# A change to a kernel

A Trainium2 kernel in raw Bass. Each change is traced through the code before it is run; then its result is given, and at the end why.

## The inputs

From the reference program:

~~~python
D_MODEL = 2048
BATCH = 1
SEQ = 512
DEPTH = 1
MIX_W = D_MODEL
POOL_W = MIX_W // 4
POOL_WINDOWS = (2, 4, 8, 16)
POOL_GROUP = POOL_W // len(POOL_WINDOWS)
GLA_W = MIX_W // 4
GLA_HEADS = 4
GLA_DV = GLA_W // GLA_HEADS
GLA_DK = GLA_DV // 2
GLA_RANK = 16
GLA_GATE_NORM = 16.0
GLA_CHUNK = 64
NSA_W = MIX_W // 2
NSA_HEAD_DIM = 64
NSA_HEADS = NSA_W // NSA_HEAD_DIM
NSA_GROUPS = 4
NSA_KV_W = NSA_GROUPS * NSA_HEAD_DIM
CMP_BLOCK = 32
CMP_STRIDE = 16
CMP_HIDDEN = 256
SLC_BLOCK = 64
N_SELECT = 16
WINDOW = 512
NSA_QBLOCK = 32
FORCE_BONUS = 100.0
FFN_HIDDEN = -(-8 * D_MODEL // (3 * 256)) * 256
EPS = 1e-6
IN_SIZES = (
    POOL_W,
    GLA_HEADS * GLA_DK,
    GLA_HEADS * GLA_DK,
    GLA_W,
    GLA_W,
    GLA_RANK,
    NSA_W,
    NSA_KV_W, NSA_KV_W,
    NSA_KV_W, NSA_KV_W,
    NSA_KV_W, NSA_KV_W,
    NSA_HEADS * 3,
)
IN_W = sum(IN_SIZES)
kernel_name = 'hybrid_pool_gla_nsa_block'
_drawn_inputs = setup_inputs
def setup_inputs(seed: int = 0) -> dict:
    key = jax.random.key(seed)
    ks = jax.random.split(key, 20)
    f32 = jnp.float32
    nrm = lambda k, shape, scale: jax.random.normal(k, shape, f32) * scale
    L, D = DEPTH, D_MODEL
    return {
        'x': nrm(ks[0], (BATCH, SEQ, D), 1.0),
        'c': nrm(ks[1], (BATCH, D), 1.0),
        'norm_mix_gain': 1.0 + nrm(ks[2], (L, D), 0.05),
        'norm_ffn_gain': 1.0 + nrm(ks[3], (L, D), 0.05),
        'w_mod': nrm(ks[4], (L, D, 6 * D), 0.5 * D ** -0.5),
        'b_mod': nrm(ks[5], (L, 6 * D), 0.02),
        'w_in': nrm(ks[6], (L, D, IN_W), D ** -0.5),
        'w_out': nrm(ks[7], (L, MIX_W, D), MIX_W ** -0.5),
        'pool_w': nrm(ks[8], (L, len(POOL_WINDOWS), POOL_GROUP, POOL_GROUP), POOL_GROUP ** -0.5),
        'pool_scale': 1.0 + nrm(ks[9], (L, POOL_W), 0.1),
        'gla_w_gk_up': nrm(ks[10], (L, GLA_RANK, GLA_HEADS * GLA_DK), GLA_RANK ** -0.5),
        'gla_b_gk': nrm(ks[11], (L, GLA_HEADS * GLA_DK), 0.02),
        'gla_norm_gain': 1.0 + nrm(ks[12], (L, GLA_DV), 0.05),
        'nsa_q_gain': 1.0 + nrm(ks[13], (L, NSA_HEAD_DIM), 0.05),
        'nsa_k_gain': 1.0 + nrm(ks[14], (L, 3, NSA_HEAD_DIM), 0.05),
        'nsa_cmp_pos': nrm(ks[15], (L, 2, CMP_BLOCK, NSA_HEAD_DIM), 0.02),
        'nsa_cmp_w1': nrm(ks[16], (L, 2, CMP_BLOCK * NSA_HEAD_DIM, CMP_HIDDEN), (CMP_BLOCK * NSA_HEAD_DIM) ** -0.5),
        'nsa_cmp_w2': nrm(ks[17], (L, 2, CMP_HIDDEN, NSA_HEAD_DIM), CMP_HIDDEN ** -0.5),
        'w_ffn_in': nrm(ks[18], (L, D, 2 * FFN_HIDDEN), D ** -0.5),
        'w_ffn_out': nrm(ks[19], (L, FFN_HIDDEN, D), FFN_HIDDEN ** -0.5),
    }
def setup_inputs(seed=0):
    import zlib
    import numpy as np
    out = dict(_drawn_inputs(seed))
    spreads = {}
    factors = {'norm_mix_gain': 4.135,
     'norm_ffn_gain': 3.877,
     'pool_scale': 4.072,
     'gla_w_gk_up': 3.573,
     'gla_b_gk': 38.889,
     'gla_norm_gain': 8.0,
     'nsa_q_gain': 8.0,
     'nsa_k_gain': 8.0,
     'nsa_cmp_pos': 34.26}
    for name, (base, spread) in spreads.items():
        noise = np.random.default_rng([zlib.crc32(name.encode()), seed]).standard_normal(out[name].shape)
        drawn = base * np.exp(spread * noise) if base else spread * noise
        out[name] = jnp.asarray(drawn.astype(out[name].dtype))
    for name, factor in factors.items():
        out[name] = (out[name] * factor).astype(out[name].dtype)
    return out
~~~

## The kernel

This version passes the check below. Parts that the changes do not touch are left out, as marked.

~~~python
from contextlib import ExitStack
import numpy as np
import concourse.bass as bass
from concourse import mybir
P = 128
D = 2048
S = 512
T = S // P
KD = D // P
U = 512
FFN = -(-8 * D // (3 * 256)) * 256
FG = FFN // (4 * P)
H, G, DH = 16, 4, 64
R = H // G
NCMP = 32
CST = 16
LH = 4
LEVELS = (64, 32, 16, 8, 4, 2, 1)
POOL_WINDOWS = (2, 4, 8, 16)
EPS = 1e-6
FAR = 1e30
UNITS_IN = 16 + 4 + 8 * KD
UNITS_OUT = 4 * KD
UNITS_FFN = 2 * KD + 16
UNITS = UNITS_IN + UNITS_OUT + FG * UNITS_FFN
RAW = 8
SPLIT = 4
V_C, V_GMIX, V_GFFN, V_B, V_GKB, V_PSC, V_SLOPE, V_POS, V_END = 0, 16, 32, 48, 144, 146, 150, 166, 198
M_SHA, M_SCA, M_GA, M_SCF, M_SHF, M_GF = 0, 16, 32, 48, 64, 80
R_QG, R_KG, R_GLA, R_END = 0, 64, 256, 384
F32, F32R, U32 = mybir.dt.float32, mybir.dt.float32r, mybir.dt.uint32
ALU = mybir.AluOpType
ACT = mybir.ActivationFunctionType
AX = mybir.AxisListType
class Chain:
    def __init__(self, eng, sem):
        self.eng, self.sem, self.n, self.off = eng, sem, 0, 0
    def __call__(self, ins):
        self.n += 1
        ins.then_inc(self.sem, 1)
        self.eng.wait_ge(self.sem, self.off + self.n)
    def enter(self, i, per):
        self.start, self.per, self.off = self.n, per, i * per
    def leave(self, count):
        assert self.n - self.start == self.per, (self.n - self.start, self.per)
        self.n, self.off = self.start + count * self.per, 0
def layer_kernel(nc, xt, wstream, mstream, vecs, rows, tabs, cmp_tab, up, pool_w, w1, w2, out):
    with ExitStack() as ctx:
        def sem(name):
            return ctx.enter_context(nc.semaphore(name))
        place = [16512]
        def at(name, shape, dt=F32, offset=None):
            size = int(np.prod(shape[1:])) * 4
            if offset is None:
                offset = place[0]
                place[0] += -(-size // 32) * 32
            assert offset + size <= 229344, name
            return nc.alloc_sbuf_tensor_at(name, shape, dt, offset=offset)
# ... lines 59 to 61 left out
        ident = at("ident", [P, P])
        ones = at("ones", [P, P])
# ... lines 64 to 70 left out
        KB = 1024
# ... lines 72 to 141 left out
        pT = at("pT", [P, 2, S])
# ... lines 143 to 162 left out
        ps = ctx.enter_context(nc.psum_tensor("ps", [P, 8, U], F32))
# ... lines 164 to 180 left out
                                                       sem("kd_saved"), sem("o_psum"))
        o_squared, o_copied, g_silu = sem("o_squared"), sem("o_copied"), sem("g_silu")
        pool_pe, pool_act = sem("pool_pe"), sem("pool_act")
        xs_shift, bd_zeroed, c_saved, c_gt, c_hid, c_hsaved, c_out, c_dve, c_act = (
            sem(n) for n in ("xs_shift", "bd_zeroed", "c_saved", "c_gt", "c_hid", "c_hsaved", "c_out", "c_dve", "c_act"))
        qk_var, qk_std, qk_norm = (sem(n) for n in ("qk_var", "qk_std", "qk_norm"))
        n_qk, n_tr, n_hi, n_lo = sem("n_qk"), sem("n_tr"), sem("n_hi"), sem("n_lo")
        kc_hi, kc_lo, k_zeroed, rq_ready, pool_own = (sem(n) for n in (
            "kc_hi", "kc_lo", "k_zeroed", "rq_ready", "pool_own"))
        s_psum, s_saved, p_ready, pt_psum, pt_saved, pt_saved_dve, pv_done = (sem(n) for n in (
            "s_psum", "s_saved", "p_ready", "pt_psum", "pt_saved", "pt_saved_dve", "pv_done"))
        cs_psum, cs_ready, cp_ready, cpt_psum, cpt_saved, cpv_done, o_read, o_saved = (sem(n) for n in (
            "cs_psum", "cs_ready", "cp_ready", "cpt_psum", "cpt_saved", "cpv_done", "o_read", "o_saved"))
        m_psum, m_hi, m_lo, mixed = sem("m_psum"), sem("m_hi"), sem("m_lo"), sem("mixed")
        x1_landed, x1_ready, x1_sq, x1_summed, u_ready, f_var, f_std, f_v, f_hi, f_ready = (sem(n) for n in (
            "x1_landed", "x1_ready", "x1_sq", "x1_summed", "u_ready", "f_var", "f_std", "f_v", "f_hi", "f_ready"))
        gate_done, gate_saved, up_saved, h_hi, h_lo, y_done, y_added = (sem(n) for n in (
            "gate_done", "gate_saved", "up_saved", "h_hi", "h_lo", "y_done", "y_added"))
        stored = sem("stored")
        block = ctx.enter_context(nc.Block())
        U_LG, U_N, U_OUT, U_FFN = 16, 20, UNITS_IN, UNITS_IN + UNITS_OUT
        units = [(g, t, r, b) for g in range(G) for t in range(T) for r in range(R) for b in range(2)]
        NU = len(units)
        PREP_AT = (8, 12, 16, 20, 24, 28)
        t_users = []
        for n in range(NU):
            t_users.append(("unit", n))
            if n // 32 + 1 < G and n % 32 in PREP_AT:
                t_users.append(("prep", 6 * (n // 32 + 1) + PREP_AT.index(n % 32)))
        t_place = {user: i for i, user in enumerate(t_users)}
        def t_bank(user):
            return 3 + t_place[user] % 2
        def on_vector(n):
            return units[n][1] >= 2 and units[n][3] == 1
        vec_saves = [sum(on_vector(i) for i in range(n + 1)) for n in range(NU)]
        act_saves = [n + 1 - vec_saves[n] for n in range(NU)]
        def prep_bank(g, step):
            return (4, 5, 6, 7, 2, 3)[step] if g == 0 else t_bank(("prep", 6 * g + step))
        POOL_ROWS = (3, 5, 2, 0, 3, 5, 4, 0, 3, 5, 4, 2, 4, 5, 3, 0)
        MOD_SUMS_IN = (95, 104, 114, 120)
        MOD_COUNT = (2, 4, 2, 0, 1, 4, 3, 0, 0, 2, 3, 2, 2, 3, 0, 0, 0, 0, 0, 0)
        MOD_WITH = [range(68 + sum(MOD_COUNT[:i]), 68 + sum(MOD_COUNT[:i + 1])) for i in range(20)]
        @block.sync
        def _(sp):
            def load_units(j, slot, wait=True):
                if wait:
                    sp.wait_ge(unit_ready, 2 * j - 6)
                sp.dma_start(raw[:, 2 * slot:2 * slot + 2, :].rearrange("p a b -> p (a b)"),
                             wstream[bass.ds(j * P, P), :]).then_inc(raw_landed[slot], 16)
            def load_mod(m, slot, wait=True, shared=None):
                if wait:
                    sp.wait_ge(mod_used, m - 3)
                    if shared is not None:
                        sp.wait_ge(shared, m - 3)
                sp.dma_start(modw[:, slot, :], mstream[bass.ds(m * P, P), :]).then_inc(mod_landed[slot], 16)
            sp.dma_start(vec[:, :], vecs).then_inc(small_landed, 16)
            sp.dma_start(ident[:, :], tabs[:, 0:P]).then_inc(small_landed, 16)
            sp.dma_start(ones[:, :], tabs[:, P:2 * P]).then_inc(small_landed, 16)
            for n in range(4):
                sp.dma_start(xT[:, 4 * n:4 * n + 4, :].rearrange("p a b -> p (a b)"),
# ... lines 241 to 286 left out
        def _(pool):
            def low_parts(first, stop):
                with pool.Fori(first, stop) as i:
                    for r in range(8):
                        s = r % SPLIT
                        pool.wait_ge(unit_hi, 8 * i + r + 1)
                        nc.gpsimd.tensor_tensor(wlo[:, s, :], raw[:, r, :], whi[:, s, :].bitcast(F32),
                                                ALU.subtract).then_inc(unit_ready, 1)
            TT = nc.gpsimd.tensor_tensor
            def low_part(u):
                pool.wait_ge(unit_hi, u + 1)
                TT(wlo[:, u % SPLIT, :], raw[:, u % 8, :], whi[:, u % SPLIT, :].bitcast(F32),
                   ALU.subtract).then_inc(unit_ready, 1)
            low_parts(0, U_OUT // 8)
            for u in range(U_OUT // 8 * 8, U_OUT):
                low_part(u)
            def gains(g):
                if g:
                    pool.wait_ge(n_tr, 6 * g)
                q_gain = row[:, R_QG:R_QG + DH].unsqueeze(1).to_broadcast([P, T * R, DH])
                for a in range(2):
                    TT(qn[:, :, :, a, :].rearrange("p t r d -> p (t r) d"),
                       q_tok[:, g, :, :].rearrange("p t (r d) -> p (t r) d", d=DH), q_gain, ALU.mult)
                for b in range(2):
                    k_gain = row[:, R_KG + (1 + b) * DH:R_KG + (2 + b) * DH].unsqueeze(1).to_broadcast([P, T, DH])
                    for a in range(2):
                        ins = TT(kn[:, :, (2 * b + a) * DH:(2 * b + a + 1) * DH],
                                 kv_tok[b][:, :, g * DH:(g + 1) * DH], k_gain, ALU.mult)
                ins.then_inc(n_qk, 1)
            own = Chain(pool, pool_own)
            def mod_row(n):
                q, d, e = 12 + n // 16, n % 16 // 2, n % 2
                if e == 0:
                    pool.wait_ge(mod_landed[d % 4], 32 * q + 16 * (d // 4 + 1))
                src = modw[:, d % 4, e * U:(e + 1) * U]
                scal = cact[:, 2 * d + e:2 * d + e + 1].to_broadcast([P, U])
                acc = pmod[q - 12][:, :]
                if d == 0 and e == 0:
                    own(TT(acc, src, scal, ALU.mult))
                    return
                own(TT(src, src, scal, ALU.mult))
                ins = TT(acc, acc, src, ALU.add)
                if e == 0:
                    own(ins)
                else:
                    ins.then_inc(mod_used, 1)
                    pool.wait_ge(mod_used, 8 * q + d + 1)
            def add_branches(tile):
                pool.wait_ge(o_read, tile + 1)
                own(TT(oacc[:, 0, :], oacc[:, 0, :], oacc[:, 1, :], ALU.add))
                TT(q_tok[:, tile // T, tile % T, :], oacc[:, 0, :], oacc[:, 2, :], ALU.add).then_inc(o_saved, 1)
            pool.wait_ge(qk_norm, 2)
            pool.wait_ge(c_gt, 32)
            gains(0)
            for u in range(U_OUT, U_OUT + 4):
                low_part(u)
            gains(1)
            pool.wait_ge(mod_read, 13)
            row_at = 0
            for tile in range(T * G):
                if tile == 2:
                    pool.wait_ge(rq_ready, 1)
                    q_j = q_tok[:, 2:4, :, :].rearrange("p g t (r d) -> p (g t r) d", d=DH)
                    TT(q_j, q_j, rq[:, 1, :].unsqueeze(2).to_broadcast([P, 2 * T * R, DH]), ALU.mult).then_inc(qk_norm, 1)
                    pool.wait_ge(qk_norm, 3)
                if tile in (3, 7):
                    gains(tile // 4 + 2)
                for n in range(row_at, row_at + POOL_ROWS[tile]):
                    mod_row(n)
                row_at += POOL_ROWS[tile]
                add_branches(tile)
            low_parts((U_OUT + 4) // 8, UNITS // 8)
            for u in range(UNITS // 8 * 8, UNITS):
                low_part(u)
        def used(u):
            return u + SPLIT
        @block.tensor
        def _(pe):
            def passes(acc, xa, xb, wa, wb, x_stationary, first, last):
                for n, (xo, wo) in enumerate(((xa, wa), (xb, wa), (xa, wb))):
                    lhs, rhs = (xo, wo) if x_stationary else (wo, xo)
                    ins = nc.tensor.matmul(acc, lhs, rhs, start=first and n == 0, stop=last and n == 2)
                return ins
            def token_block(u0, xH, xL, nk, bank, free, after, shifted):
                for k in range(nk):
                    s = k % SPLIT
                    pe.wait_ge(unit_ready, u0 + (k + 1))
                    for t in range(T):
                        if k == 0:
                            pe.wait_ge(*free(t))
                            if shifted:
                                pe.wait_ge(xs_shift, t + 1)
                        tok = slice(t * P, (t + 1) * P)
                        ins = passes(ps[:, bank + t, :], xH[:, k, tok], xL[:, k, tok], whi[:, s, :], wlo[:, s, :],
                                     True, k == 0, k == nk - 1)
                        if t == T - 1:
                            ins.then_inc(unit_used, 1)
                        elif k == nk - 1:
                            ins.then_inc(tile_done, 1)
                    after(k)
# ... lines 387 to 418 left out
            def sum_squares(k):
                pe.wait_ge(sq_ready, k + 1)
                nc.tensor.matmul(ps[:, 0, :], ones[:, :], xsq[:, k % 2, :], start=k == 0,
                                 stop=k == KD - 1).then_inc(sq_summed, 1)
            def square_pair(d):
                sum_squares(2 * d)
                sum_squares(2 * d + 1)
# ... lines 426 to 430 left out
            def sum_columns(q, bank):
                pe.wait_ge(mod_used, 8 * q + 8)
                pe.wait_ge(mod_read, q + 1)
                for j in range(4):
                    ins = nc.tensor.matmul(ps[:, bank, j:j + 1], macc[:, j * P:(j + 1) * P], ones[:, 0:1],
                                           start=True, stop=True)
                ins.then_inc(mod_summed, 1)
            def sum_pool_columns(bank):
                pe.wait_ge(mod_used, 120)
                for i in range(3):
                    for j in range(4):
                        ins = nc.tensor.matmul(ps[:, bank, 4 * i + j:4 * i + j + 1], pmod[i][:, j * P:(j + 1) * P],
                                               ones[:, 0:1], start=True, stop=True)
                ins.then_inc(mod_summed, 3)
# ... lines 445 to 454 left out
            def gate_inputs():
                pe.wait_ge(gla_const, 16 * 5)
                pe.wait_ge(act_gla, 1)
                pe.wait_ge(proj_saved, 4)
                for f in range(2):
                    ins = nc.tensor.matmul(ps[:, 4 + f, :], upw[0:16, f * P:(f + 1) * P], lgT[0:16, :], start=True,
                                           stop=True)
                ins.then_inc(pe_gla, 1)
                for t in range(T):
                    ins = nc.tensor.transpose(ps[:, 6, t * 64:(t + 1) * 64], lgT[0:64, t * P:(t + 1) * P],
                                              ident[0:64, 0:64])
                ins.then_inc(pe_gla, 1)
# ... lines 467 to 481 left out
            def decayed_keys():
                pe.wait_ge(lev_qk, 8)
                pe.wait_ge(lev_cp, 30)
                for t in range(T):
                    for f in range(2):
                        ins = nc.tensor.transpose(ps[:, 4 + t // 2, (t % 2) * 256 + f * P:(t % 2) * 256 + (f + 1) * P],
                                                  kd[0][:, f, t * P:(t + 1) * P], ident[:, :])
                ins.then_inc(kd_psum, 1)
# ... lines 490 to 528 left out
            def pool_mix(g):
                pe.wait_ge(pool_act, g + 1)
                nc.tensor.matmul(ps[:, 4 + g, :], poolw[:, g * P:(g + 1) * P], poolD[:, g, :],
                                 start=True, stop=True).then_inc(pool_pe, 1)
            def compress(v, i):
                if i == 0:
# ... lines 535 to 546 left out
            def beside(n):
                if n == 0:
                    gate_inputs()
                elif n < 5:
                    level_part(0, n - 1)
                elif 10 <= n < 38:
                    level_part(1 + (n - 10) // 4, (n - 10) % 4)
                elif n == 39:
                    decayed_keys()
                elif 40 <= n < 44:
                    linear_attention(n - 40)
                elif 48 <= n < 52:
                    pool_windows(n - 48)
                elif 52 <= n < 56:
                    pool_mix(n - 52)
                elif 66 <= n < 74:
                    compress(0, 2 * (n - 66))
                elif n == 75:
                    pe.wait_ge(c_hsaved, 1)
                    pe.wait_ge(w2_landed, 16)
                    for m in range(2):
                        ins = nc.tensor.matmul(ps[:, 6, 0:DH], hid[:, m, :], w2s[:, 0, m, :], start=m == 0, stop=m == 1)
                    ins.then_inc(c_out, 1)
                elif n == 78:
                    pe.wait_ge(c_dve, 1)
                    nc.tensor.transpose(ps[:, 7, 0:P], kcn[:, :, :].rearrange("p a b -> p (a b)"),
                                        ident[:, :]).then_inc(c_out, 1)
                elif 79 <= n < 87:
                    compress(1, 2 * (n - 79))
                elif 88 <= n < 92:
                    g = n - 88
                    pe.wait_ge(c_act, g + 1)
                    pe.wait_ge(c_dve, 2)
                    for m in range(2):
                        ins = nc.tensor.matmul(ps[:, 6 + g % 2, 0:DH], hrep[:, m, :], w2s[:, 1, m, :],
                                               start=m == 0, stop=m == 1)
                    ins.then_inc(c_out, 1)
                elif n in MOD_SUMS_IN:
                    if n == MOD_SUMS_IN[0]:
                        pe.wait_ge(c_saved, 1)
                    sum_columns(8 + MOD_SUMS_IN.index(n), 7)
            for i in range(8):
                u0 = U_N + KD * i
                if i == 3:
                    column_block(u0, hmH, hmL, lambda c: (proj_saved, 4 * i + c + 1), lambda k: (hm_ready, KD), 0,
                                 after=lambda k: beside(KD * i + k))
                else:
                    token_block(u0, hmH, hmL, KD, 0, lambda t: (proj_saved, 4 * i + t + 1),
                                after=lambda k: beside(KD * i + k), shifted=i == 4)
            def pt_done(n):
                if on_vector(n):
                    pe.wait_ge(pt_saved_dve, vec_saves[n])
                else:
                    pe.wait_ge(pt_saved, act_saves[n])
            def t_free(user):
                if t_place[user] >= 2:
                    kind, i = t_users[t_place[user] - 2]
                    if kind == "unit":
                        pt_done(i)
                    else:
                        pe.wait_ge(n_lo, i + 1)
            def prep(g, step):
                bank = prep_bank(g, step)
                if step == 0:
                    pe.wait_ge(n_qk, g + 1)
                if g == 0 and step >= 4:
                    pe.wait_ge(proj_saved, 36)
                if g:
                    t_free(("prep", 6 * g + step))
                for i in range(4):
                    if step < 2:
                        src = kn[:, i, step * P:(step + 1) * P]
                    else:
                        src = qn[:, step - 2, i, :, :].rearrange("p a d -> p (a d)")
                    ins = nc.tensor.transpose(ps[:, bank, i * P:(i + 1) * P], src, ident[:, :])
                ins.then_inc(n_tr, 1)
            def scores(n):
                g, t, r, b = units[n]
                if r == 0 and b == 0:
                    pe.wait_ge(n_lo, 6 if g == 0 else 6 * g + t + 3)
                if n < 3:
                    pe.wait_ge(proj_saved, 36)
                    pe.wait_ge(k_zeroed, 1)
                else:
                    pe.wait_ge(s_saved, n - 2)
                w = (S, 3 * P, 3 * P, S)[t]
                q_ = qs[g % 2][:, t, r * P:(r + 1) * P]
                nc.tensor.matmul(ps[:, n % 3, 0:w], q_, kA[g % 2][:, b, 0:w], start=True, stop=False)
                nc.tensor.matmul(ps[:, n % 3, 0:w], q_, kB[g % 2][:, b, 0:w], start=False,
                                 stop=True).then_inc(s_psum, 1)
            def cmp_scores(tile):
                g, t = tile // T, tile % T
                if tile:
                    pe.wait_ge(o_read, tile)
                else:
                    pe.wait_ge(kc_lo, 1)
                key = slice(g * NCMP, (g + 1) * NCMP)
                for r in range(R):
                    q_ = qs[g % 2][:, t, r * P:(r + 1) * P]
                    dst = ps[:, 7, r * NCMP:(r + 1) * NCMP]
                    nc.tensor.matmul(dst, q_, kcA[:, key], start=True, stop=False)
                    ins = nc.tensor.matmul(dst, q_, kcB[:, key], start=False, stop=True)
                ins.then_inc(cs_psum, 1)
            def cmp_transpose(tile):
                pe.wait_ge(cp_ready, tile + 1)
                nc.tensor.transpose(ps[:, 7, P:2 * P], pc[:, :], ident[:, :]).then_inc(cpt_psum, 1)
            def cmp_values(tile):
                pe.wait_ge(cpt_saved, tile + 1)
                nc.tensor.matmul(ps[:, 7, 256:512], pcT[:, :], bd[:, tile // T, :], start=True,
                                 stop=True).then_inc(cpv_done, 1)
            def transposes(n):
                t = units[n][1]
                pe.wait_ge(p_ready, n + 1)
                t_free(("unit", n))
                for c in range(t + 1):
                    ins = nc.tensor.transpose(ps[:, t_bank(("unit", n)), c * P:(c + 1) * P],
                                              pbuf[:, n % 2, c * P:(c + 1) * P], ident[:, :])
                ins.then_inc(pt_psum, 1)
            def values(n):
                g, t, r, b = units[n]
                pt_done(n)
                if r == 0 and b == 0 and T * g + t >= 2:
                    pe.wait_ge(o_read, T * g + t - 1)
                for c in range(t + 1):
                    v_b = kv_tok[b][:, c, G * DH + g * DH:G * DH + (g + 1) * DH]
                    ins = nc.tensor.matmul(ps[:, 5 + t % 2, b * 256 + r * DH:b * 256 + (r + 1) * DH],
                                           pT[:, n % 2, c * P:(c + 1) * P], v_b, start=c == 0, stop=c == t)
                ins.then_inc(pv_done, 1)
            pe.wait_ge(c_saved, 1)
            for step in range(6):
# ... lines 677 to 679 left out
            for n in range(NU + 4):
                tile, m = n // 8, n % 32
                if n + 3 < NU:
                    scores(n + 3)
                if n < NU:
                    transposes(n)
                if 1 <= n <= NU:
                    values(n - 1)
                if n % 8 == 6 and n < NU:
                    cmp_scores(tile)
                if n % 8 == 1 and tile:
                    cmp_transpose(tile - 1)
                if n % 8 == 2 and tile:
                    cmp_values(tile - 1)
                if n // 32 + 1 < G and m in PREP_AT:
                    prep(n // 32 + 1, PREP_AT.index(m))
            pe.wait_ge(o_saved, 16)
            for k in range(4, KD):
                if k >= 8:
                    pe.wait_ge(m_lo, k - 3)
                for t in range(T):
                    if k < 8:
                        src = v_tok[:, t, (k - 4) * P:(k - 3) * P]
                    else:
                        src = q_tok[:, (k - 8) // 2, t, k % 2 * P:(k % 2 + 1) * P]
                    ins = nc.tensor.transpose(ps[:, 4 + k % 4, t * P:(t + 1) * P], src, ident[:, :])
                ins.then_inc(m_psum, 1)
            def weight_unit(u, s, bank, kq, xH, xL, nk, ready=None):
                pe.wait_ge(unit_ready, u + 1)
                for kk in range(4):
                    k = 4 * kq + kk
                    if ready is not None:
                        pe.wait_ge(*ready(k))
                    col = slice(kk * P, (kk + 1) * P)
                    ins = passes(ps[:, bank, :], xH[:, k, :], xL[:, k, :], whi[:, s, col], wlo[:, s, col],
                                 False, k == 0, k == nk - 1)
                ins.then_inc(unit_used, 1)
            def norm_sum(c):
                pe.wait_ge(x1_sq, c + 1)
                nc.tensor.matmul(ps[:, 7, :], ones[:, :], x1sq[:, c % 2, :], start=c == 0,
                                 stop=c == KD - 1).then_inc(x1_summed, 1)
            for c in range(KD):
# ... lines 722 to 734 left out
            def hf_ready(k):
                return f_ready, k + 1
# ... lines 737 to 747 left out
            def gate_tile(u, n, p):
                pe.wait_ge(gate_saved, n - 1)
                for kq in range(4):
                    weight_unit(u + kq, kq, 2 * (p % 2), kq, hfH, hfL, KD)
            def up_tile(u, n, p):
                pe.wait_ge(up_saved, n - 1)
                for kq in range(4):
                    weight_unit(u + kq, kq, 2 * (p % 2) + 1, kq, hfH, hfL, KD)
            def down_tiles(u, g):
                for d in range(KD):
                    pe.wait_ge(y_added, 16 * g + d + 1)
                    weight_unit(u + d, d % 4, 4 + d % 4, 0, huH, huL, 4,
                                (lambda k: (h_lo, 4 * g + (k + 1))) if d == 0 else None)
            with pe.Fori(0, FG - 1) as j:
                base = U_FFN + 32 + UNITS_FFN * j
                gate_tile(base, 4 * j + 4, 0)
                down_tiles(base + 4, j)
                up_tile(base + 20, 4 * j + 4, 0)
                for p in range(1, 4):
                    gate_tile(base + 24 + 8 * (p - 1), 4 * j + (4 + p), p)
                    up_tile(base + 28 + 8 * (p - 1), 4 * j + (4 + p), p)
            down_tiles(UNITS - 16, FG - 1)
        @block.scalar
        def _(act):
            A = nc.scalar.activation
            def split(rounds, first, stop):
                for k in range(first, stop):
                    if k % 2 == 0:
                        act.wait_ge(raw_landed[k % 8 // 2], 16 * rounds + 16 * (k // 8 + 1))
                    act.wait_ge(unit_used, 8 * rounds + (k + 1))
                    A(whi[:, k % SPLIT, :], raw[:, k % 8, :], ACT.Copy).then_inc(unit_hi, 1)
# ... lines 779 to 812 left out
            def high(u):
                if u % 2 == 0:
                    act.wait_ge(raw_landed[u % 8 // 2], 16 * (u // 8 + 1))
                act.wait_ge(unit_used, u + 1)
                A(whi[:, u % SPLIT, :], raw[:, u % 8, :], ACT.Copy).then_inc(unit_hi, 1)
# ... lines 818 to 833 left out
            def compress_hidden(v):
                act.wait_ge(c_hid, v + 1)
                for m in range(2):
                    ins = A(hid[:, m, :], ps[:, 4 + m, 0:P], ACT.Silu)
                ins.then_inc(c_hsaved, 1)
            def repeat_hidden(g):
                for r in range(R):
                    ins = A(hrep[:, :, r * 32:(r + 1) * 32], hid[:, :, g * 32:(g + 1) * 32], ACT.Copy)
                ins.then_inc(c_act, 1)
# ... lines 843 to 931 left out
            def prep_high(g, step):
                act.wait_ge(n_tr, 6 * g + step + 1)
                if step == 0 and g >= 2:
                    act.wait_ge(s_psum, 32 * (g - 1))
                    act.wait_ge(cs_psum, T * (g - 1))
                dst = kA[g % 2][:, step, :] if step < 2 else qs[g % 2][:, step - 2, :]
                A(dst, ps[:, prep_bank(g, step), :], ACT.Copy).then_inc(n_hi, 1)
            def exps(n):
                g, t, r, b = units[n]
                w = (t + 1) * P
                act.wait_ge(s_saved, n + 1)
                if n >= 2:
                    act.wait_ge(pt_psum, n - 1)
                A(pbuf[:, n % 2, 0:w], sbuf[:, n % 4, 0:w], ACT.Exp, bias=mneg[:, n % 32:n % 32 + 1], scale=-1.0,
                  accum_out=den[:, t, r, 1 + b:2 + b]).then_inc(p_ready, 1)
            def save_pt(n):
                w = (units[n][1] + 1) * P
                act.wait_ge(pt_psum, n + 1)
                if n >= 2:
                    act.wait_ge(pv_done, n - 1)
                A(pT[:, n % 2, 0:w], ps[:, t_bank(("unit", n)), 0:w], ACT.Copy).then_inc(pt_saved, 1)
            for step in range(6):
                prep_high(0, step)
            A(kcA[:, :], kcT[:, :], ACT.Copy).then_inc(kc_hi, 1)
            exps(0)
            for n in range(NU + 3):
                tile, m = n // 8, n % 32
                if n + 1 < NU:
                    exps(n + 1)
                if n < NU and not on_vector(n):
                    save_pt(n)
                if n % 8 == 0 and tile:
                    act.wait_ge(cs_ready, tile)
                    A(pc[:, :], sc[:, :], ACT.Exp, scale=-1.0).then_inc(cp_ready, 1)
                if n % 8 == 1 and tile:
                    act.wait_ge(cpt_psum, tile)
                    A(pcT[:, :], ps[:, 7, P:2 * P], ACT.Copy).then_inc(cpt_saved, 1)
                if n // 32 + 1 < G and m in PREP_AT:
                    prep_high(n // 32 + 1, PREP_AT.index(m))
                if n == 16:
                    act.wait_ge(qk_var, 3)
                    A(rq[:, 1, :], rq[:, 1, :], ACT.Sqrt).then_inc(qk_std, 1)
            act.wait_ge(o_saved, 16)
            for k in range(KD):
# ... lines 976 to 985 left out
            def square(c):
                act.wait_ge(x1_ready, c + 1)
                if c >= 2:
                    act.wait_ge(x1_summed, c - 1)
                A(x1sq[:, c % 2, :], x1T[:, c, :], ACT.Square).then_inc(x1_sq, 1)
# ... lines 991 to 998 left out
            def hf_high(k):
                act.wait_ge(f_v, k + 1)
                A(hfH[:, k, :], uT[:, k, :], ACT.Identity,
                  bias=modc[:, M_SHF + k:M_SHF + k + 1]).then_inc(f_hi, 1)
            FIRST = (U_FFN + 4) // 8
            def gate_act(n, b):
                act.wait_ge(gate_saved, n)
                act.wait_ge(up_saved, n - 1)
                A(gsil[:, b % 2, :], ps[:, 2 * (b % 2), :], ACT.Silu).then_inc(gate_saved, 1)
            def h_high(n, b):
                act.wait_ge(up_saved, n + 1)
                A(huH[:, b, :], hfull[:, b % 2, :], ACT.Copy).then_inc(h_hi, 1)
            for k in range(4):
# ... lines 1012 to 1021 left out
            split(FIRST, 21, 23)
            act.wait_ge(up_saved, 1)
            A(gsil[:, 0, :], ps[:, 4, :], ACT.Silu).then_inc(gate_saved, 1)
            h_high(1, 1)
            split(FIRST, 23, 25)
            h_high(2, 2)
            split(FIRST, 25, 28)
            act.wait_ge(up_saved, 2)
            A(gsil[:, 1, :], ps[:, 6, :], ACT.Silu).then_inc(gate_saved, 1)
            split(FIRST, 28, 32)
# ... lines 1032 to 1045 left out
        def _(dve):
            own = Chain(dve, dve_own)
            V = nc.vector
# ... lines 1049 to 1065 left out
            def add_mod(q):
                for d in range(8):
                    mod_step(q, d, 0)
                    mod_step(q, d, 1)
# ... lines 1070 to 1117 left out
            def finish_mod(q, bank):
                dve.wait_ge(mod_summed, q + 1)
                V.tensor_tensor(modc[:, bass.ds(32 + 4 * (q - 8), 4)], ps[:, bank, 0:4],
                                vec[:, bass.ds(V_B + 32 + 4 * (q - 8), 4)], ALU.add).then_inc(mod_read, 1)
                dve.wait_ge(mod_read, q + 2)
# ... lines 1123 to 1150 left out
            def halves(a, hs):
                return a.rearrange("p f s -> p (f s)").rearrange("p (n a s) -> p n a s", a=2, s=hs)
            def decay(l):
                hs = LEVELS[l - 1]
                e = halves(ee[l % 2][:, :, :], hs)
                b = bc.rearrange("p (n a s) -> p n a s", a=2, s=hs)
                ref = b[:, :, 0, hs - 1:hs].to_broadcast([P, S // hs, hs])
                if l >= 3:
                    dve.wait_ge(lev_qk, l - 2)
                V.tensor_tensor(e[:, :, 0, :], ref, b[:, :, 0, :], ALU.subtract)
                V.tensor_tensor(e[:, :, 1, :], b[:, :, 1, :], ref, ALU.subtract).then_inc(lev_e, 1)
            def weigh(l):
                hs = LEVELS[l - 1]
                dve.wait_ge(lev_exp, l)
                if l >= 3:
                    dve.wait_ge(lev_att, 4 * (l - 2) + 4)
                e = halves(ee[l % 2][:, :, :], hs)
                qv, kv = halves(qkT[:, 0:2, :], hs), halves(qkT[:, 2:4, :], hs)
                qo, ko = halves(qd[l % 2][:, :, :], hs), halves(kd[l % 2][:, :, :], hs)
                V.tensor_tensor(ko[:, :, 0, :], kv[:, :, 0, :], e[:, :, 0, :], ALU.mult)
                V.tensor_tensor(qo[:, :, 1, :], qv[:, :, 1, :], e[:, :, 1, :], ALU.mult).then_inc(lev_qk, 1)
            def copies(l):
                for t in range(T):
                    dve.wait_ge(lev_att, 4 * l + t + 1)
                    mask = gmask[:, l:l + 1, :].bitcast(U32).to_broadcast([P, LH, P])
                    src = ps[:, 4 + t, :].rearrange("p (h i) -> p h i", h=LH)
                    if l:
                        dve.wait_ge(lev_cp, 4 * l - 4 + t + 1)
                    V.copy_predicated(att[:, t * LH:(t + 1) * LH, :], mask, src).then_inc(lev_cp, 1)
# ... lines 1180 to 1293 left out
            def square_queries(half):
                q_h = q_tok[:, 2:4, 2 * half:2 * half + 2, :]
                own(V.tensor_tensor(nsq2[:, :, :, :], q_h, q_h, ALU.mult))
                dst = rq[:, 1, :].rearrange("p (g t r) -> p g t r", g=2, t=T)[:, :, 2 * half:2 * half + 2, :]
                own(V.tensor_reduce(dst.rearrange("p g t r -> p g (t r)"),
                                    nsq2[:, :, :, :].rearrange("p g t (r d) -> p g (t r) d", d=DH), AX.X, ALU.add))
                if half:
                    V.tensor_scalar(rq[:, 1, :], rq[:, 1, :], 1.0 / DH, EPS, ALU.mult, ALU.add).then_inc(qk_var, 1)
            def invert_queries():
                dve.wait_ge(qk_std, 3)
                own(V.reciprocal(rq[:, 1, :], rq[:, 1, :]))
                V.tensor_scalar(rq[:, 1, :], rq[:, 1, :], -DH ** -0.5, None, ALU.mult).then_inc(rq_ready, 1)
            def prep_low(g, step):
                bank = prep_bank(g, step)
                dve.wait_ge(n_hi, 6 * g + step + 1)
                if step < 2:
                    V.tensor_tensor(kB[g % 2][0:64, step, :], ps[0:64, bank, :],
                                    kA[g % 2][0:64, step, :].bitcast(F32), ALU.subtract).then_inc(n_lo, 1)
                else:
                    low = qs[g % 2][64:128, step - 2, :]
                    V.tensor_tensor(low, ps[64:128, bank, :], low.bitcast(F32), ALU.subtract).then_inc(n_lo, 1)
            def bias(g, r):
                own(V.tensor_scalar(biasT[:, r, :], dist[:, :], vec[:, V_SLOPE + g * R + r:V_SLOPE + g * R + r + 1],
                                    None, ALU.mult))
            def cmp_soft(tile):
                g, t = tile // T, tile % T
                dve.wait_ge(nsa_const, 16)
                dve.wait_ge(cs_psum, tile + 1)
                if tile:
                    dve.wait_ge(cp_ready, tile)
                own(V.tensor_tensor(sc[:, :], ps[:, 7, 0:R * NCMP], cmpb[:, t, g * R * NCMP:(g + 1) * R * NCMP], ALU.add))
                s3 = sc[:, :].rearrange("p (r n) -> p r n", r=R)
                own(V.tensor_reduce(mc[:, :], s3, AX.X, ALU.min))
                own(V.tensor_scalar(mc[:, :], mc[:, :], 1e-6 * FAR, None, ALU.min))
                V.tensor_tensor(s3, s3, mc[:, :].unsqueeze(2).to_broadcast([P, R, NCMP]),
                                ALU.subtract).then_inc(cs_ready, 1)
            def cmp_sum(tile):
                t = tile % T
                dve.wait_ge(cp_ready, tile + 1)
                own(V.tensor_reduce(den[:, t, :, 0], pc[:, :].rearrange("p (r n) -> p r n", r=R), AX.X, ALU.add))
                own(V.tensor_scalar(den[:, t, :, 0], den[:, t, :, 0], 1e-30, None, ALU.max))
            def combine(tile):
                g, t = tile // T, tile % T
                dve.wait_ge(p_ready, 8 * (tile + 1))
                own(V.reciprocal(coef[:, t, :, :], den[:, t, :, :]))
                gt_t = gN[:, t, 16 + g * 12:28 + g * 12].rearrange("p (r b) -> p r b", b=3)
                own(V.tensor_tensor(coef[:, t, :, :], coef[:, t, :, :], gt_t, ALU.mult))
                dve.wait_ge(pv_done, 8 * (tile + 1))
                dve.wait_ge(cpv_done, tile + 1)
                if tile:
                    dve.wait_ge(o_saved, tile)
                for b in range(3):
                    src = ps[:, 7, 256:512] if b == 0 else ps[:, 5 + t % 2, (b - 1) * 256:b * 256]
                    ins = V.tensor_tensor(oacc[:, b, :].rearrange("p (r d) -> p r d", r=R),
                                          src.rearrange("p (r d) -> p r d", r=R),
                                          coef[:, t, :, b:b + 1].to_broadcast([P, R, DH]), ALU.mult)
                ins.then_inc(o_read, 1)
# ... lines 1351 to 1354 left out
            for step in range(6):
                prep_low(0, step)
            V.memset(mc[:, :], 0.0).then_inc(k_zeroed, 1)
            dve.wait_ge(dist_landed, 16)
# ... lines 1359 to 1363 left out
            def reduce_scores(n):
                g, t, r, b = units[n]
                m, w = n % 32, (t + 1) * P
                dve.wait_ge(s_psum, n + 1)
                if n >= 4:
                    dve.wait_ge(p_ready, n - 3)
                dve.sem_inc(dve_steps, 1)
                V.tensor_tensor_reduce(out=sbuf[:, n % 4, 0:w], in0=ps[:, n % 3, 0:w], in1=biasT[:, r, S - w:S],
                                       scale=1.0, scalar=3e38, op0=ALU.add, op1=ALU.min,
                                       accum_out=mneg[:, m:m + 1]).then_inc(s_saved, 1)
            def save_pt(n):
                w = (units[n][1] + 1) * P
                dve.wait_ge(pt_psum, n + 1)
                if n >= 2:
                    dve.wait_ge(pv_done, n - 1)
                V.tensor_copy(pT[:, n % 2, 0:w], ps[:, t_bank(("unit", n)), 0:w]).then_inc(pt_saved_dve, 1)
            for n in range(NU + 7):
                tile, m = n // 8, n % 32
                if n < NU:
                    reduce_scores(n)
                if 0 <= n - 4 < NU and on_vector(n - 4):
                    save_pt(n - 4)
                if 0 <= n - 5 < NU - 32 and (n - 5) % 32 in PREP_AT:
                    prep_low((n - 5) // 32 + 1, PREP_AT.index((n - 5) % 32))
                if n % 8 == 2 and tile:
                    cmp_soft(tile - 1)
                if n % 8 == 5 and tile:
                    cmp_sum(tile - 1)
                if n % 8 == 6 and tile:
                    combine(tile - 1)
                if n // 32 + 1 < G and m >= 26:
                    r, b = units[n][2:]
                    if b == 0 or r == R - 1:
                        dve.wait_ge(s_saved, n + b)
                        bias(n // 32 + 1, r - 1 + b)
                if n in (10, 13):
                    square_queries((n - 10) // 3)
                if n == 18:
                    invert_queries()
            dve.wait_ge(mod_used, 120)
            for k in range(KD):
                dve.wait_ge(m_hi, k + 1)
                src = poolT[:, k, :] if k < 4 else ps[:, 4 + k % 4, :]
                V.tensor_tensor(mixL[:, k, :], src, mixH[:, k, :].bitcast(F32), ALU.subtract).then_inc(m_lo, 1)
            def finish_pool_mod(bank):
                dve.wait_ge(mod_summed, 15)
                V.tensor_tensor(modc[:, 48:60], ps[:, bank, 0:12], vec[:, V_B + 48:V_B + 60], ALU.add).then_inc(mod_read, 3)
                dve.wait_ge(mod_read, 16)
            dve.wait_ge(x1_landed, 16 * 4)
            for c in range(KD):
# ... lines 1414 to 1418 left out
                for n in range(4 * c, 4 * c + 4):
                    if n % 8 == 0 and n:
                        finish_mod(14 + n // 8, 6)
                    if n == 8:
# ... lines 1423 to 1429 left out
            def hf_value(k):
                V.scalar_tensor_tensor(out=uT[:, k, :], in0=x1T[:, k, :], scalar=acol[:, k:k + 1], in1=ps[:, 7, :],
                                       op0=ALU.mult, op1=ALU.mult).then_inc(f_v, 1)
# ... lines 1433 to 1444 left out
            def hidden(n, b, bank):
                dve.wait_ge(gate_saved, n + 1)
                V.tensor_tensor(hfull[:, b % 2, :], gsil[:, b % 2, :], ps[:, bank, :], ALU.mult).then_inc(up_saved, 1)
            def hidden_low(n, b):
                dve.wait_ge(up_saved, n + 1)
                dve.wait_ge(h_hi, n + 1)
                V.tensor_tensor(huL[:, b, :], hfull[:, b % 2, :], huH[:, b, :].bitcast(F32),
                                ALU.subtract).then_inc(h_lo, 1)
# ... lines 1453 to 1460 left out
            def add_down(g, used_at):
                for d in range(KD):
                    dve.wait_ge(unit_used, used_at + (d + 1))
                    dve.wait_ge(y_added, 16 * g + (d + 4))
                    V.scalar_tensor_tensor(out=x1T[:, d, :], in0=ps[:, 4 + d % 4, :],
                                           scalar=modc[:, M_GF + d:M_GF + d + 1], in1=x1T[:, d, :],
                                           op0=ALU.mult, op1=ALU.add).then_inc(y_added, 1)
# ... lines 1468 to 1498 left out
    units = np.zeros((UNITS, P, U), np.float32)
    def k_tiles(w):
        return w.reshape(-1, P, w.shape[1])
# ... lines 1502 to 1509 left out
    def column_tile(w, c):
        tile = w[:, c * P:(c + 1) * P]
        return tile.reshape(-1, 4, P, P).transpose(0, 2, 1, 3).reshape(-1, P, U)
    gate = [column_tile(w_f, c) for c in range(4 * FG)]
    up = [column_tile(w_f, 4 * FG + c) for c in range(4 * FG)]
    def down(g):
        return np.concatenate([column_tile(w_y[4 * P * g:4 * P * (g + 1)], d) for d in range(KD)])
# ... lines 1517 to 1530 left out
    def cols(v):
        return v.reshape(-1, P).T
# ... lines 1533 to 1545 left out
def kernel(**inputs):
    import concourse.bacc as bacc
    from concourse.bass_utils import run_bass_kernel_spmd
    arrays = {n: np.ascontiguousarray(v) for n, v in lay_out({k: np.asarray(v) for k, v in inputs.items()}).items()}
    nc = bacc.Bacc("TRN2", target_bir_lowering=False, num_devices=1)
    args = {n: nc.dram_tensor("in_" + n, v.shape, mybir.dt.from_np(v.dtype), kind="ExternalInput").ap()
            for n, v in arrays.items()}
    y = nc.dram_tensor("out_y", (D, S), F32, kind="ExternalOutput").ap()
    layer_kernel(nc, out=y, **args)
    r = run_bass_kernel_spmd(nc, [{"in_" + n: v for n, v in arrays.items()}], core_ids=[0])
    return r.results[0]["out_y"].T.reshape(1, S, D)
~~~

## The check

Each version is built for the chip and then run in the instruction-level simulator with its race detector on. The run must end, and the outputs must be finite and agree with the reference within bounds. A version can fail by a data race, a semaphore race, a deadlock, NaN or inf, wrong values, a read of memory that it has not written, or a refusal by the build. The simulator fills memory that was never written with NaN and refuses most reads of bytes that still belong to an earlier tile.

## Change 1, to the kernel above

~~~diff
--- before.py
+++ after.py
@@ -216,7 +216,6 @@
         act_saves = [n + 1 - vec_saves[n] for n in range(NU)]
         def prep_bank(g, step):
             return (4, 5, 6, 7, 2, 3)[step] if g == 0 else t_bank(("prep", 6 * g + step))
-        POOL_ROWS = (3, 5, 2, 0, 3, 5, 4, 0, 3, 5, 4, 2, 4, 5, 3, 0)
         MOD_SUMS_IN = (95, 104, 114, 120)
         MOD_COUNT = (2, 4, 2, 0, 1, 4, 3, 0, 0, 2, 3, 2, 2, 3, 0, 0, 0, 0, 0, 0)
         MOD_WITH = [range(68 + sum(MOD_COUNT[:i]), 68 + sum(MOD_COUNT[:i + 1])) for i in range(20)]
@@ -342,18 +341,16 @@
                 low_part(u)
             gains(1)
             pool.wait_ge(mod_read, 13)
-            row_at = 0
             for tile in range(T * G):
-                if tile == 2:
+                if tile == 3:
                     pool.wait_ge(rq_ready, 1)
                     q_j = q_tok[:, 2:4, :, :].rearrange("p g t (r d) -> p (g t r) d", d=DH)
                     TT(q_j, q_j, rq[:, 1, :].unsqueeze(2).to_broadcast([P, 2 * T * R, DH]), ALU.mult).then_inc(qk_norm, 1)
                     pool.wait_ge(qk_norm, 3)
-                if tile in (3, 7):
-                    gains(tile // 4 + 2)
-                for n in range(row_at, row_at + POOL_ROWS[tile]):
+                if tile in (4, 8):
+                    gains(tile // 4 + 1)
+                for n in range(3 * tile, 3 * tile + 3):
                     mod_row(n)
-                row_at += POOL_ROWS[tile]
                 add_branches(tile)
             low_parts((U_OUT + 4) // 8, UNITS // 8)
             for u in range(UNITS // 8 * 8, UNITS):
@@ -689,7 +686,7 @@
                     cmp_scores(tile)
                 if n % 8 == 1 and tile:
                     cmp_transpose(tile - 1)
-                if n % 8 == 2 and tile:
+                if n % 8 == 3 and tile:
                     cmp_values(tile - 1)
                 if n // 32 + 1 < G and m in PREP_AT:
                     prep(n // 32 + 1, PREP_AT.index(m))
@@ -958,12 +955,12 @@
                 tile, m = n // 8, n % 32
                 if n + 1 < NU:
                     exps(n + 1)
-                if n < NU and not on_vector(n):
-                    save_pt(n)
                 if n % 8 == 0 and tile:
                     act.wait_ge(cs_ready, tile)
                     A(pc[:, :], sc[:, :], ACT.Exp, scale=-1.0).then_inc(cp_ready, 1)
-                if n % 8 == 1 and tile:
+                if n < NU and not on_vector(n):
+                    save_pt(n)
+                if n % 8 == 2 and tile:
                     act.wait_ge(cpt_psum, tile)
                     A(pcT[:, :], ps[:, 7, P:2 * P], ACT.Copy).then_inc(cpt_saved, 1)
                 if n // 32 + 1 < G and m in PREP_AT:
@@ -1383,11 +1380,9 @@
                     reduce_scores(n)
                 if 0 <= n - 4 < NU and on_vector(n - 4):
                     save_pt(n - 4)
-                if 0 <= n - 5 < NU - 32 and (n - 5) % 32 in PREP_AT:
-                    prep_low((n - 5) // 32 + 1, PREP_AT.index((n - 5) % 32))
-                if n % 8 == 2 and tile:
+                if n % 8 == 0 and tile:
                     cmp_soft(tile - 1)
-                if n % 8 == 5 and tile:
+                if n % 8 == 3 and tile:
                     cmp_sum(tile - 1)
                 if n % 8 == 6 and tile:
                     combine(tile - 1)
@@ -1396,6 +1391,8 @@
                     if b == 0 or r == R - 1:
                         dve.wait_ge(s_saved, n + b)
                         bias(n // 32 + 1, r - 1 + b)
+                if n // 32 + 1 < G and m - 2 in PREP_AT:
+                    prep_low(n // 32 + 1, PREP_AT.index(m - 2))
                 if n in (10, 13):
                     square_queries((n - 10) // 3)
                 if n == 18:
~~~

### Trace

1. The hunks in order.
- `POOL_ROWS` goes; Pool's `mod_row` calls become `range(3 * tile, 3 * tile + 3)`. This touches `pmod`, `modw`, `mod_used`.
- Pool scales `q_tok[:, 2:4]` at tile 3 instead of 2. `gains(2)` and `gains(3)` move from tiles 3 and 7 to tiles 4 and 8. This touches `qn`, `kn`, `n_qk`, `n_tr`, `rq_ready`, `qk_norm`.
- PE `cmp_values` moves from `n % 8 == 2` to 3 (bank 7, columns 256:512, `cpv_done`).
- ACT puts the `pc` exponential before `save_pt`. The `pcT` copy moves from `n % 8 == 1` to 2.
- DVE `cmp_soft` moves from 2 to 0 and `cmp_sum` from 5 to 3. `prep_low` moves from five iterations after its `prep` to two, placed after `bias` (banks 3/4, `n_hi`, `n_lo`).

2. Row counts. The removed tuple sums to 3+5+2+0+3+5+4+0+3+5+4+2+4+5+3+0 = 48, and 3*16 = 48. Tile 0 runs rows 0..2, tile 8 rows 24..26, tile 15 rows 45..47. Each row still waits `mod_landed[d % 4]` when `e == 0`, and a `d` pair split over tiles keeps its order. `mod_used` still reaches 120.

3. Does scaling at tile 3 come before the reads? `gains(2)` at tile 4 is the first reader of scaled group 2, and Pool passes `pool.wait_ge(qk_norm, 3)` before it. `rq_ready` is incremented in DVE iteration 18. Group 2 of `q_tok` is overwritten by `add_branches(8)`, after `gains(2)`; group 3 by `add_branches(12)`, after `gains(3)`. The index `tile // 4 + 1` gives 2 and 3, as `tile // 4 + 2` did for 3 and 7.

4. Can `gains(2)` come too late for PE? `prep(2, 0)` runs in PE iteration 40 and waits `n_qk` 3. Pool first needs `o_read` 4, from `combine(3)` in DVE iteration 38. That asks `pv_done` 32 (PE iteration 32), `cpv_done` 4 (PE 35) and `s_psum` 39 (PE 35). None asks for PE iteration 40, so this hunk alone makes no cycle.

5. The compressed branch, tile 0. PE 6 issues `cmp_scores(0)`. DVE 8 runs `cmp_soft(0)` on `cs_psum` 1. ACT 8 waits `cs_ready` 1 and writes `pc`; PE 9 transposes on `cp_ready` 1; ACT 10 copies to `pcT` on `cpt_psum` 1; PE 11 runs `cmp_values(0)` on `cpt_saved` 1. DVE 11 sums `pc`, and DVE 14 combines on `cpv_done` 1. `pc` is rewritten in ACT 16 only after `cs_ready` 2, which DVE increments after its iteration 11. Bank 7 is rewritten by `cmp_scores(1)` after `o_read` 1.

6. Does ACT's wait on `cs_ready` before `save_pt(8)` close a loop? DVE 8 needs `s_psum` 9, from `scores(8)` in PE 5, and `p_ready` 5. It does not need `save_pt(8)`. Its own `save_pt(4)` is not run, because `on_vector(4)` is false. No loop here.

7. Now `prep_low`. First trip: `PREP_AT` 8, so `prep(1, 0)` is in PE 8, `prep_high(1, 0)` in ACT 8 waits `n_tr` 7, and `prep_low(1, 0)` in DVE 10 waits `n_hi` 7. PE 8 does `values(7)`, where unit 7 has t = 0 and is saved by ACT in iteration 7. This works, and `transposes(10)` then gets `n_lo` 7 from DVE 10, which needs only `scores(10)` from PE 7. The trips at 12 and 16 are alike: PE 16's `values(15)` has t = 1, again saved by ACT.

8. Middle trip, `PREP_AT` 20. Is the vector-side save now behind `prep_low`? Unit 19 has t = 19//8 = 2, r = 1, b = 1, so `on_vector(19)` is true and `vec_saves[19]` is 2 (units 17 and 19).
- PE iteration 20 issues `scores(23)`, `transposes(20)`, then `values(19)`. That calls `pt_done(19)`, which is `pe.wait_ge(pt_saved_dve, vec_saves[n])` with value 2. Only afterwards does iteration 20 reach `prep(1, 3)`.
- `pt_saved_dve` reaches 2 only through DVE `save_pt(n - 4)` with n = 23.
- DVE iteration 22 has m - 2 = 20, index 3, and calls `prep_low(1, 3)`. It starts with `dve.wait_ge(n_hi, 6 * g + step + 1)`, value 10.
- `n_hi` 10 comes from ACT `prep_high(1, 3)`, which waits `n_tr` 10.
- `n_tr` 10 is incremented by `prep(1, 3)`, behind the blocked `values(19)` on PE.

9. Check for an escape. `n_tr` after group 0 is 6; steps 0, 1 and 2 of group 1 bring it to 9. Only `prep` is printed as incrementing it. `n_hi` likewise stands at 9. `pt_saved_dve` is 1 after unit 17, saved in DVE 21. Unit 19 cannot be saved earlier, since DVE's program order puts iteration 22's wait before iteration 23. The same semaphore values arise at any engine speed.

10. Do PE and DVE really get this far? PE 19's `transposes(19)` needs unit 17's save in DVE 21. That iteration needs `scores(21)` from PE 18 and `p_ready` 18, and has no `prep_low`. PE 18's `transposes(18)` frees its bank through `prep(1, 2)`: the users run unit 16, prep, unit 17, unit 18, so it waits `n_lo` 9. DVE 18 gives that: it needs `scores(18)` from PE 15 and `n_hi` 9 from PE 16's prep, then does `invert_queries`, which waits `qk_std` 3 from the end of ACT 16; ACT gets there. Both queues reach the cycle. The former placement put this `prep_low` in DVE 25, behind the save of unit 19 in DVE 23, so no such cycle stood there.

11. Remaining places. Steps 4 and 5 at 24 and 28 have the same shape: units 23 and 27 are vector units saved in DVE 27 and 31, while `prep_low` sits in 26 and 30. They would block too, but lie later. No unordered access appears in the printed changes before the first block. The left-out Pool or SP lines cannot release `n_tr`. Part of `beside`, `level_part` and `save_tile` is left out, but all belong to earlier phases.

12. Weighing: the cycle PE `values(19)` → DVE `save_pt(19)` → DVE `prep_low(1, 3)` → ACT `prep_high(1, 3)` → PE `prep(1, 3)` is certain on every schedule and is met in group 0. The moved compressed branch and Pool work look sound. The forecast is that the run stops in a deadlock.

Verdict before the run: it deadlocks (chance of passing: 2 in 100).

### Result

The version deadlocked.

~~~text
DeadlockException: Deadlock detected!
simulate(): machine quiescent with 32 timeline(s) still parked — deadlock:
  core 0 I-11295: parked on SemWait { wait: SyncWait { sync_type: semaphore, id: 171, ant_name: Some("n_hi"), wait_mode: sem_ge_imm, wait_value: Some(10), wait_reg: None }, receive_overhead_ns: 7 }
  core 0 I-13032: parked on SemWait { wait: SyncWait { sync_type: semaphore, id: 127, ant_name: Some("mod_used"), wait_mode: sem_ge_reg, wait_value: None, wait_reg: Some("SP_tmp_405") }, receive_overhead_ns: 0 }
  core 0 I-4023: parked on SemWait { wait: SyncWait { sync_type: semaphore, id: 183, ant_name: Some("pt_saved_dve"), wait_mode: sem_ge_imm, wait_value: Some(2), wait_reg: None }, receive_overhead_ns: 29 }
[cut]
~~~

## Trying a fix

Step 8's cycle: `n_hi` 10 and `pt_saved_dve` 2 match; the message is cut. `prep_low` must follow `save_pt(19)`. The same slip stands in `cmp_soft(2)`: DVE 24 waits `cs_psum` 3, behind PE 22's `values(21)`, whose save is in DVE 25. Each moves one iteration later.

~~~diff
--- before.py
+++ after.py
@@ -1381,5 +1381,5 @@
                 if 0 <= n - 4 < NU and on_vector(n - 4):
                     save_pt(n - 4)
-                if n % 8 == 0 and tile:
+                if n % 8 == 1 and tile:
                     cmp_soft(tile - 1)
                 if n % 8 == 3 and tile:
@@ -1392,6 +1392,6 @@
                         dve.wait_ge(s_saved, n + b)
                         bias(n // 32 + 1, r - 1 + b)
-                if n // 32 + 1 < G and m - 2 in PREP_AT:
-                    prep_low(n // 32 + 1, PREP_AT.index(m - 2))
+                if n // 32 + 1 < G and m - 3 in PREP_AT:
+                    prep_low(n // 32 + 1, PREP_AT.index(m - 3))
                 if n in (10, 13):
                     square_queries((n - 10) // 3)
~~~

DVE 23, 27 and 31 save units 19, 23 and 27 before `prep_low`; DVE 25 saves unit 21 before `cmp_soft(2)`. The last step, 28 + 3 = 31, stays in its group. ACT 24 now waits for DVE 25, which needs `p_ready` 22 from ACT 20, so no loop returns. `cmp_sum` still follows in DVE 27. The risk left is the left-out SP loading order beside the moved Pool rows; a pass is likely. Chance of passing: 88 in 100.

The patched version passed the check.

The run confirms that the patched version ends and agrees with the reference; it was not run on a chip. Both moves cure by order: no wait is dropped. Neither move was tested alone, so the `cmp_soft` cycle rests on the printed lines and no run showed it. Part of the change is given up: `prep_low` comes three iterations after its `prep` instead of two, and `cmp_soft` starts at `n % 8 == 1`. The printed code shows no other place to mend.

## Why change 1 failed

The deciding rule comes from the code: each engine runs its own program in order, and no increment behind a blocked wait can arrive. It holds for `cmp_soft(2)` as well as for `prep_low(1, 3)`. Before the change `cmp_soft(2)` stood in DVE iteration 26, behind the save of unit 21 in 25. A chip would hang too (not run): the Trainium skill's page "Debugging Trainium Hangs" lists unsatisfiable semaphore waits as a cause.

The trace in hindsight. The forecast was right. Steps 8 to 10 decided it, and they hold.

Step 7 is false where it says DVE 10 "needs only `scores(10)` from PE 7": `reduce_scores(10)` also waits `p_ready` 7, and `prep_low(1, 0)` waits `n_hi` 7. Both arrive, so its conclusion holds. Step 11 says that part of `beside` is left out: PE's `beside` is printed whole. The definition of `level_part` is not printed, and no `save_tile` appears in the printed code. The finding does not rest on this.

Step 12 is false where it says that the moved compressed branch looks sound. Steps 5 and 6 followed only tile 0, whose units are all saved by ACT. At tile 2, `cmp_scores(2)` in PE 22 stands behind `values(21)`, and unit 21 is a vector unit, so `cmp_soft(2)` in DVE 24 would block before the save in DVE 25. The deadlock at `prep_low(1, 3)` comes first and hid it.

Recounting confirms the 48 rows, `n_lo` 9 for `transposes(18)`, and DVE 27 and 31 for units 23 and 27. The later trips of step 11 were not run in the failing version, because the first one stops the machine. The patched version keeps the moved Pool work, which supports steps 2 to 4 for the simulator. The waits and increments named in step 8 are all printed.

To carry over. When a wait is moved earlier in one engine's loop, list the increments that the same engine issues between the new and the old place, and check whether the engine that must satisfy the wait needs one of them first. Do this for each moved wait. Try a trip on which work is split by a condition such as `on_vector`, not only the first trips.
